# A change to a kernel

A Trainium2 kernel in raw Bass. Each change is traced through the code before it is run; then its result is given, and at the end why.

## The inputs

From the reference program:

~~~python
D_MODEL = 1024
BATCH = 1
SEQ = 256
DEPTH = 2
GROUP_WIDTH = D_MODEL // 4
HEAD_DIM = 64
N_HEADS_GROUP = GROUP_WIDTH // HEAD_DIM
D_MIX = 4 * GROUP_WIDTH
MOBA_BLOCK = 256
MOBA_TOPK = 3
MOBA_Q_CHUNK = 32
MLA_Q_RANK = 192
MLA_KV_RANK = 128
MLA_NOPE = 64
MLA_ROPE = 32
MLA_V = HEAD_DIM
MLA_QK = MLA_NOPE + MLA_ROPE
SB_Q_BLOCK = 128
SSM_HEADDIM = 64
SSM_HEADS = GROUP_WIDTH // SSM_HEADDIM
SSM_GROUPS = 2
SSM_STATE = 64
SSM_CONV = 4
SSM_CHUNK = 128
SSM_XBC = GROUP_WIDTH + 2 * SSM_GROUPS * SSM_STATE
D_FF = 2816
FFN_CONV = 3
ROPE_THETA = 10000.0
ATTN_Q_BLOCK = 128
EPS = 1e-6
MOBA_COLS = 3 * GROUP_WIDTH
MLA_COLS = MLA_Q_RANK + MLA_KV_RANK + MLA_ROPE
SB_COLS = 3 * GROUP_WIDTH
SSM_COLS = GROUP_WIDTH + SSM_XBC + SSM_HEADS
IN_COLS = MOBA_COLS + MLA_COLS + SB_COLS + SSM_COLS
CHUNK = 64
N_META = 16
META_PAD = CHUNK - N_META
A_HEADS = 8
IDX_HEADS = 8
IDX_DIM = 64
DSA_MAX_K = 256
A_QBLK = 64
B_HEADS = 8
B_VDIM = 2 * HEAD_DIM
C_HEADS = 8
C_KV_HEADS = 2
def setup_inputs(seed=0):
    out = dict(first_inputs(seed))
    for name, value in second_inputs(seed + 1).items():
        if name != "x":
            out[name + "_2"] = value
    return out
def setup_inputs(seed=0):
    import zlib
    import numpy as np
    out = dict(_drawn_inputs(seed))
    spreads = {}
    factors = {'ssm_conv_b': 3.555,
     'ffn_conv_b': 2.813,
     'ffn1_norm_2': 3.292,
     'ffn2_norm_2': 3.893,
     'ev_a_q_norm_2': 8.0,
     'ev_a_k_norm_2': 8.0,
     'od_c_q_norm_2': 8.0,
     'od_c_k_norm_2': 8.0,
     'od_c_sinks_2': 8.0,
     'od_d_scale_2': 4.419}
    for name, (base, spread) in spreads.items():
        noise = np.random.default_rng([zlib.crc32(name.encode()), seed]).standard_normal(out[name].shape)
        drawn = base * np.exp(spread * noise) if base else spread * noise
        out[name] = __import__('jax').numpy.asarray(drawn.astype(out[name].dtype))
    for name, factor in factors.items():
        out[name] = (out[name] * factor).astype(out[name].dtype)
    return out
~~~

## The kernel

This version passes the check below. Parts that the changes do not touch are left out, as marked.

~~~python
from collections import namedtuple
from contextlib import ExitStack
import numpy as np
import concourse.bass as bass
from concourse import mybir
F32 = mybir.dt.float32
F32R = mybir.dt.float32r
I32 = mybir.dt.int32
ALU = mybir.AluOpType
ACT = mybir.ActivationFunctionType
AX = mybir.AxisListType
P = 128
D = 1024
KD = D // P
SEQ = 256
META = 16
TT = SEQ + META
DEPTH = 2
FF = 2816
KF = FF // P
NSPLIT = KF + KD
WIN, WOUT = KD * 2 * P, KF * P
HD = 64
TOPK = min(256, SEQ // 4)
# ... lines 25 to 29 left out
RETAINED = [(0, 128), (128, 128), (256, META)]
# ... lines 31 to 37 left out
SIGNALS = '''
# ... lines 39 to 45 left out
    v_ready v_zero kr_ready qk_ready pv_done pv_copied
    sm_qk sm_nb sm_exp sm_p sm_pt sm_ptc
# ... lines 48 to 54 stand in the diff
    def ffn(f):
        nonlocal split
        for j in range(NSPLIT):
            split += 1
# ... lines 59 to 81 left out
    return out
EARLY = (0, 1, 5)
# ... lines 84 to 94 stand in the diff
def columns(widths):
    at, out = 0, {}
# ... lines 97 to 106 left out
CC = columns([("ident", 128), ("ones", 128), ("blk", 128), ("rot", 128), ("rot_mla", 128), ("later", 128),
# ... lines 108 to 153 left out
    for kt, (t0, tl) in enumerate(RETAINED):
# ... lines 155 to 162 left out
    for qt, (t0, tl) in enumerate(KEYS3):
# ... lines 164 to 167 left out
def build_program(nc, wmix, wfi, wfo, wmla, params, consts, masks, xin, positions, out):
    chunks = plan_chunks()
    mix_at = {}
    at = 0
    for source, width, _ in chunks:
        if source[0] == "mix":
            mix_at[source[1]] = at
            at += P * width
    out_at = at
    with ExitStack() as ctx:
# ... lines 178 to 183 stand in the diff
        con = sb("con", [P, CC["end"]])
        mask = sb("mask", [P, 3, TT])
        rstd = sb("rstd", [P, TT])
# ... lines 187 to 193 stand in the diff
                return ffn_ctx.enter_context(nc.sbuf_tensor(name, shape, dt))
            split = sbf("split", [P, 4, WOUT])
            whi, wlo = [split[:, i, :] for i in range(2)], [split[:, 2 + i, :] for i in range(2)]
            Hhi, Hlo = sbf("Hhi", [P, KD, TT]), sbf("Hlo", [P, KD, TT])
            hidhi, hidlo = sbf("hidhi", [P, KF, TT]), sbf("hidlo", [P, KF, TT])
        more = sb("more", [P, 4 * WOUT])
        G = sb("G", [P, 8, TT])
        HP = G
        wm = sb("wm", [P, WM])
        H = sb("H", [P, KD, TT])
        early_at = [t[:].rearrange("p k t -> p (k t)")[:, 0:WIN] for t in (H, G)]
# ... lines 205 to 210 stand in the diff
        IQ, IK = PT[:, 0, :, :], PT[:, 1, 0, :]
        posi = PT[:, 0, 0, 0:SEQ].bitcast(I32)
# ... lines 213 to 217 left out
        cols = small[:, 29:45]
# ... lines 219 to 231 left out
        lane_a = Lane(0, (W0, W1, W2), QK, VP, PT, PB, negmax, rowsum, sinkex)
        wc = (spare(PT_AT + 8 * SEQ, [4, SEQ]), spare(PT_AT + 12 * SEQ, [4, SEQ]), PT[:, 2, :, :])
        lane_mb = Lane(12, wc, QK, VP, PT, PB, negmax, rowsum, None)
        lane_ml = Lane(4, wb, spare(QK_AT, [8, TT]), vb, spare(PT_AT, [2, 4, SEQ]), spare(PB_AT, [4, TT]), small[:, 1:5],
# ... lines 236 to 241 stand in the diff
            place += 4 * (TT - t0)
        lane_b2 = Lane(4, wb, spare(QK_AT, [8, TT]), spare(QK_AT + 8 * TT, [3, 8, P]), ret_pt, None, None, None, None)
        lane_b3 = Lane(4, wb, QK, VP, spare(PT_AT, [3, 4, TT]), spare(PB_AT, [4, TT]), small[:, 1:5], small[:, 5:9],
                       small[:, 9:13])
        SBQ = MIX[:, 8:12, 0:SEQ]
# ... lines 247 to 263 left out
        S = Signals(*[ctx.enter_context(nc.semaphore(n)) for n in SIGNALS.split()])
        def C(name, width, rows=P):
# ... lines 266 to 268 left out
        ident, ones, blk = C("ident", P), C("ones", P), C("blk", P)
        def wat(slot, n, w):
            return wa[:, slot, 0:n * w].rearrange("p (k c) -> p k c", k=n)
        WA = (S.wa0, S.wa1)
# ... lines 273 to 282 left out
        def norm_plan(lane, T, n, src, dst, ms=None, gains=None, rows=P, width=P, one=None, groups=None, rot=None,
                      post=None, scaled=False, sig=shared, tall=None):
            src = lane.at + src if isinstance(src, int) else src
            ms = src if ms is None else lane.at + ms
            groups = tuple(range(n)) if groups is None else groups
            widths = width if isinstance(width, tuple) else (width,)
            return NormPlan(lane, T, n, src, ms, dst, gains, rows, widths, ones if one is None else one, groups, rot,
                            post, scaled, sig, tall or (rows,) * n)
        def per_head(a, n):
            return a.unsqueeze(1).to_broadcast([a.shape[0], n, a.shape[1]])
        def moba_qk(l):
            return norm_plan(lane_mb, SEQ, 4, 0, QK[:, 0:4, 0:SEQ], gains=[A(f"mobaq{l}")] * 2 + [A(f"mobak{l}")] * 2,
                             width=HD, one=blk, rot=rope64, sig=of_moba)
# ... lines 296 to 303 left out
        def mla_qk(l, k):
            return norm_plan((lane_ml, lane_mk)[k], SEQ, 4, 0, lane_ml.QK[0:96, 4 * k:4 * k + 4, 0:SEQ],
                             gains=[A(f"mlak{l}" if k else f"mlaq{l}", 0, 96)] * 4, rows=96, width=96, rot=rope_mla, sig=of_mla)
        def ssm_out(l):
            return norm_plan(lane_ss, SEQ, 2, wb[2][:, 0:2, 0:SEQ], MIX[:, 6:8, 0:SEQ], ms=0,
                             gains=[A(f"ssmg{l}", i) for i in range(2)], width=256, groups=(0, 0), sig=of_ssm)
# ... lines 310 to 316 stand in the diff
            return qk[HD * (h % 2):HD * (h % 2) + HD, t, :]
        def soft1():
# ... lines 319 to 348 left out
        def chunk_counter():
            taken = [0]
            def take(n=1):
                taken[0] += n
                return taken[0] - n
# ... lines 354 to 356 left out
        def _(sp):
            sp.dma_start(X[:, :, META:TT], xin[:, 0:KD * SEQ].rearrange("p (k t) -> p k t", k=KD)).then_inc(S.x_in, 16)
            sp.dma_start(par[:], params).then_inc(S.par_in, 16)
            take = chunk_counter()
# ... lines 361 to 364 left out
            def load_mix(n):
                for _ in range(n):
                    c = take()
                    source, width, _done = chunks[c]
                    slot_free(c)
                    src = wmix[mix_at[source[1]]:mix_at[source[1]] + P * width].rearrange("(p w) -> p w", p=P)
                    sp.dma_start(wa[:, c % 2, 0:width], src).then_inc(WA[c % 2], 16)
            def load_early(f, j):
                sp.dma_start(early_at[j], wfi[f * KF + j]).then_inc(EARLY_IN[j], 16)
            def load_ffn(f):
                early = 2 if f in EARLY else 0
                c = take(NSPLIT - early) - early
                for j in range(early, early + 2):
                    slot_free(c + j)
                    sp.dma_start(wa[:, (c + j) % 2, 0:WIN], wfi[f * KF + j]).then_inc(WA[(c + j) % 2], 16)
                with sp.Fori(0, (KF - 2 - early) // 4) as i:
                    for r in range(4):
                        slot = (c + r) % 2
                        sp.wait_ge(S.w_lo, 4 * i + (NSPLIT * f + early + r + 1))
                        sp.dma_start(wa[:, slot, 0:WIN], wfi[bass.ds(i * 4 + (f * KF + 2 + early + r), 1)].rearrange(
                            "o p w -> (o p) w")).then_inc(WA[slot], 16)
                for j in range(KF - early, KF):
                    slot_free(c + j)
                    sp.dma_start(wa[:, (c + j) % 2, 0:WIN], wfi[f * KF + j]).then_inc(WA[(c + j) % 2], 16)
                for m in range(KD):
                    slot_free(c + KF + m)
                    sp.dma_start(wa[:, (c + m) % 2, 0:WOUT], wfo[f * KD + m]).then_inc(WA[(c + m) % 2], 16)
# ... lines 392 to 397 left out
            sp.dma_start(wa[:, 0, 0:MIX1[0] // 2], first[:, 0:MIX1[0] // 2]).then_inc(S.w_first, 16)
            sp.dma_start(wa[:, 0, MIX1[0] // 2:MIX1[0]], first[:, MIX1[0] // 2:MIX1[0]]).then_inc(WA[0], 16)
# ... lines 400 to 421 left out
            width = 12 * 256
# ... lines 423 to 442 left out
        def _(pe):
            upto, take = counter(), chunk_counter()
            acts, xs, ffns, norms = [4], [0], [0], [0]
            def landed(c):
                pe.wait_ge(WA[c % 2], 16 * (c // 2 + 1))
                return c % 2
            def input_norm(T, bank=0):
                pe.wait_ge(S.sq_sum, upto(S.sq_sum, KD))
                pe.matmul(PS[:, bank, 0:T], ones, sqsum[:, 0:T], start=True, stop=True).then_inc(S.sumsq, 1)
# ... lines 452 to 472 left out
            def tiles(w, cuts, T, src=None, kt=KD, rows=P):
                src = H if src is None else src
                for c0, m, place in cuts:
                    for k in range(kt):
                        if k == 4 and second_half[0] is not None:
                            pe.wait_ge(S.h_ready, second_half[0])
                            second_half[0] = None
                        mm = pe.matmul(places[T][0:m, place, 0:T], w[0:rows, k, c0:c0 + m], src[0:rows, k, 0:T],
                                       start=k == 0, stop=k == kt - 1)
                return mm
            def tokens(w, c0, n, toks, spots, src=None, kt=KD):
                src = H if src is None else src
                for (t0, tl), (bank, at) in zip(toks, spots):
                    for k in range(kt):
                        mm = pe.matmul(PS[0:tl, bank, at:at + n], src[:, k, t0:t0 + tl], w[:, k, c0:c0 + n],
                                       start=k == 0, stop=k == kt - 1)
                return mm
            def use(c, base, n, w):
                assert take() == base + c
                return wat(landed(base + c), n, w)
            def mean_square(q):
                ps, W = places[q.T], q.lane.W
                pe.wait_ge(q.sig.sq, upto(q.sig.sq))
                for i, g in enumerate(q.groups):
                    mm = pe.matmul(ps[0:q.rows, q.ms + g, 0:q.T], q.one[0:q.tall[i], 0:q.rows], W[1][0:q.tall[i], i, 0:q.T],
                                   start=g not in q.groups[:i], stop=g not in q.groups[i + 1:])
                mm.then_inc(q.sig.ms, 1)
                upto(q.sig.rs)
# ... lines 501 to 532 left out
            def mixer1(l):
# ... lines 534 to 648 left out
                for kt in range(2):
                    for n in range(2):
                        c0 = (2 * kt + n) * P
# ... lines 652 to 657 left out
                for kt in range(2):
                    for g in range(2):
                        lo, c0 = HD * g, 256 * kt
# ... lines 661 to 665 left out
                wo = [use(6, base, KD, P * PER1)]
# ... lines 667 to 694 left out
            def attend_scores(a, qt):
# ... lines 696 to 700 left out
                for i, (q, k) in enumerate(a.heads):
# ... lines 702 to 704 left out
                    if i == 1:
                        meta(0)
                        meta(1).then_inc(S.sm_even, 1)
                pe.wait_ge(S.sm_even, upto(S.sm_even))
# ... lines 709 to 728 left out
            def even():
# ... lines 730 to 733 left out
                dsa = [sparse_plan(g) for g in range(2)]
                jobs, visits = [0], [0]
                def fill(name, w=None):
                    f = jobs[0]
                    assert FILL[f][0] == name
# ... lines 739 to 753 stand in the diff
                    if v:
                        pe.wait_ge(S.ix_relu, upto(S.ix_relu))
# ... lines 756 to 767 left out
                def token_parts(w, kt, bank):
                    t0, tl = KEYS3[kt]
                    for j in range(KD):
                        mm = pe.matmul(PS[0:tl, bank, :], H[:, j, t0:t0 + tl], w[:, j, :], start=j == 0, stop=j == 7)
                        if j == 7:
                            mm.then_inc(S.dv_in, 1)
                        if j % 2:
                            yield
                def decay_scores(g, kt):
                    t0, tl = RETAINED[kt]
                    if kt:
                        pe.wait_ge(S.rt_m, upto(S.rt_m))
                    for j in range(4):
                        h = 4 * g + j
                        mm = pe.matmul(PS[0:tl, at + j, 0:TT - t0], half(4 + h // 2, h, lane.QK)[:, t0:t0 + tl],
                                       half(h // 2, h, lane.QK)[:, t0:TT], start=True, stop=True)
                    mm.then_inc(S.rt_s, 1)
                def retained(g):
                    pe.wait_ge(S.rt_m, upto(S.rt_m))
                    for j in range(4):
                        for kt, (t0, tl) in enumerate(RETAINED):
                            mm = pe.matmul(PS[:, at + j, t0:TT], lane.VP[0:tl, kt, 4 * g + j, :], lane.PT[kt][0:tl, j, :],
                                           start=kt == 0, stop=kt == 2)
                    mm.then_inc(S.rt_pv, 1)
                from_gained(use(0, base, KD, 512), [(P * i, P, i) for i in range(4)], TT, 6).then_inc(S.prod_done, 1)
# ... lines 793 to 795 left out
                tokens(w, P, 8, KEYS3, [(5, 0), (5, 8), (5, 16)]).then_inc(S.prod_done, 1)
# ... lines 797 to 808 left out
                for _ in token_parts(wv, 1, 3):
                    logits()
                pe.wait_ge(S.dv_out, 1)
                tokens(wv, 0, 512, KEYS3[2:], [(2, 0)]).then_inc(S.dv_in, 1)
# ... lines 813 to 821 stand in the diff
                for a in dsa:
                    attend_scores(a, 0)
# ... lines 824 to 834 stand in the diff
                    attend_transposes(a, 1)
                fill("rk", w)
# ... lines 837 to 890 stand in the diff
                pe.wait_ge(S.nr_done, upto(S.nr_done))
                for m in range(KD):
                    if m == 4:
                        pe.wait_ge(S.out2_in, 16)
                        wo.append(VP_out)
                    if m == 6:
                        pe.wait_ge(S.out3_in, 16)
# ... lines 898 to 902 left out
            def odd():
# ... lines 904 to 907 left out
                def stream(i):
                    if i >= 2:
                        pe.wait_ge(S.dx_out, i - 1)
                    mm = tiles(wd, [(P * (3 - i), P, 6 + i % 2)], TT)
                    mm.then_inc(S.dx_tile, 1) if i < 3 else mm.then_inc(S.prod_done, 1)
                def window_project(m, ks, first, last):
                    w = wo[m // PER_ODD]
                    for j in ks:
                        c0 = P * (m % PER_ODD)
# ... lines 917 to 920 left out
                from_gained(use(0, base, KD, 512), [(P * i, P, i) for i in range(4)], TT, 6).then_inc(S.prod_done, 1)
# ... lines 922 to 924 left out
                tokens(w, 256, P, KEYS3, [(7, 0), (7, P), (7, 2 * P)]).then_inc(S.prod_done, 1)
# ... lines 926 to 947 left out
                pe.wait_ge(S.pool_y, upto(S.pool_y))
# ... lines 949 to 951 left out
                wo = [use(4, base, KD, P * PER_ODD)]
# ... lines 953 to 955 left out
                pe.wait_ge(S.mix_ready, upto(S.mix_ready))
# ... lines 957 to 968 left out
            def product3(o, hi, lo, xhi, xlo, first, last):
                pe.matmul(o, hi, xhi, start=first, stop=False)
                pe.matmul(o, hi, xlo, start=False, stop=False)
                return pe.matmul(o, lo, xhi, start=False, stop=last)
            def ffn(T, plain=True):
# ... lines 974 to 976 left out
                def pair(i, r, new=False, xhi=Hhi, xlo=Hlo, group=1):
# ... lines 978 to 981 left out
                    hi, lo = (w[r % 2][:, 0:WIN].rearrange("p (k c) -> p k c", k=KD) for w in (whi, wlo))
# ... lines 983 to 1008 left out
                with pe.Fori(0, 2) as i:
                    for r in range(4):
                        pe.wait_ge(S.w_lo, 4 * i + (n + KF + r + 1))
                        pe.wait_ge(S.x_tile, 4 * i + (xs[0] - 4 + r + 1)) if xs[0] >= 4 else None
                        hi, lo = (w[r % 2][:, 0:WOUT].rearrange("p (k c) -> p k c", k=KF) for w in (whi, wlo))
# ... lines 1014 to 1033 left out
        def _(act):
            upto, take = counter(), chunk_counter()
# ... lines 1036 to 1041 left out
            def use_exp_and_ln():
                act.preload_act_table_set("natural_log_exp_and_others")
# ... lines 1044 to 1053 left out
            def round_chunk(c, n, width, i=0):
                slot = c % 2
# ... lines 1056 to 1096 left out
            def soft_exp(a, qt):
                q0, ql = a.tiles[qt]
                pb, keys = a.lane.PB, q0 + ql
# ... lines 1100 to 1112 left out
            def mixer1(l):
# ... lines 1114 to 1137 left out
                act.copy(SBQ, places[SEQ][:, 0:4, :]).then_inc(S.qk_ready, 1)
# ... lines 1139 to 1150 left out
                act.copy(ZS[:, :, 0:SEQ], places[SEQ][:, 12:14, :]).then_inc(S.z_out, 1)
# ... lines 1152 to 1154 left out
                act.activation(ZS[:, :, 0:SEQ], ZS[:, :, 0:SEQ], ACT.Silu).then_inc(S.ssm_xc, 1)
# ... lines 1156 to 1192 left out
            def attend_exp(a, qt):
                ql, keys = KEYS3[qt][1], sum(KEYS3[qt])
# ... lines 1195 to 1209 left out
            def even():
# ... lines 1211 to 1213 left out
                dsa = [sparse_plan(g) for g in range(2)]
                jobs, visits = [0], [0]
                def filled_tile(name):
                    f = jobs[0]
# ... lines 1218 to 1229 stand in the diff
                    jobs[0] += 1
                def relu():
# ... lines 1232 to 1234 left out
                    if v >= 2:
                        act.wait_ge(S.ix_acc, v - 1)
# ... lines 1237 to 1242 stand in the diff
                    relu()
                product(base + 2)
                squares_of(q)
                for _ in range(4):
                    relu()
# ... lines 1248 to 1296 stand in the diff
            def odd():
                base = take(4)
                q, k = qk2(lane_a, "odq", 4, 0, True), qk2(lane_b3, "odk", 2, 4)
                swa = [window_plan(g) for g in range(2)]
                def stream(i):
                    act.wait_ge(S.dx_tile, i + 1) if i < 3 else product(base + 2)
                    act.copy(DX[:, 3 - i, :], PS[:, 6 + i % 2, 0:TT]).then_inc(S.dx_out, 1)
# ... lines 1304 to 1333 left out
            def ffn(T, nxt, conv=None):
# ... lines 1335 to 1337 left out
                def pair(i, r, prepare, first=False):
# ... lines 1339 to 1355 left out
                    act.activation(W2[:, r % 2, 0:T], W1[:, 2 * (r % 2), 0:T], ACT.Silu).then_inc(S.silu_done, 1)
# ... lines 1357 to 1413 left out
        def _(dve):
            upto, take = counter(), chunk_counter()
# ... lines 1416 to 1428 left out
            def input_norm_split(T, t0, gain):
                dve.wait_ge(S.rstd_ready, upto(S.rstd_ready))
                def tiles(j):
                    return (W0, W1)[j // 2][:, 2 * (j % 2):2 * (j % 2) + 2, 0:T]
# ... lines 1433 to 1701 left out
            def even():
# ... lines 1703 to 1708 left out
                dsa = [sparse_plan(g) for g in range(2)]
# ... lines 1710 to 1713 left out
                def weighted_logits():
                    v = visits[0]
                    qt, pair = v // 4, v % 4
                    ql, keys, sc, adm = tile(qt)
# ... lines 1718 to 1723 left out
                        if j == 0:
                            chain(ins)
# ... lines 1726 to 1735 stand in the diff
                    dve.tensor_tensor(out=pk, in0=pk, in1=adm, op=ALU.add).then_inc(S.picked_ready, 1)
                    dve.wait_ge(S.picked_ready, upto(S.picked_ready))
                def values_of(kt):
                    tl = KEYS3[kt][1]
                    dve.wait_ge(S.dv_in, kt + 1)
                    copy_heads(VP, tl, kt, 0, 8, PS[0:tl, (2, 3, 2)[kt], :]).then_inc(S.dv_out, 1)
                def turned_tile(name, i):
                    f = FILL.index((name, i))
                    dve.wait_ge(S.fill_in, f + 1)
                    ins = dve.tensor_tensor(out=wb[1 + (name == "turn_k")][:, i, :], in0=PS[:, f % 2, 0:TT], in1=C("rsin", TT),
                                            op=ALU.mult)
                    ins.then_inc((S.ring0, S.ring1)[f % 2], 1)
                def roped(kk):
# ... lines 1749 to 1751 left out
                    if kk:
                        ins.then_inc(S.ret_ready, 1)
                    else:
                        chain(ins)
                        dve.tensor_tensor(out=x, in0=x, in1=C("rq", 4 * TT).rearrange("p (m t) -> p m t", m=4), op=ALU.mult)
                def decayed(g, kt):
                    t0, tl = RETAINED[kt]
                    dve.wait_ge(S.rt_s, upto(S.rt_s))
                    for j in range(4):
                        c0 = CC["kdec"] + 8 * kt + 4 * g + j
                        ins = dve.scalar_tensor_tensor(out=lane.PT[kt][0:tl, j, :], in0=PS[0:tl, at + j, 0:TT - t0],
                                                       scalar=con[0:tl, c0:c0 + 1], in1=C("tri", TT)[0:tl, 0:TT - t0],
                                                       op0=ALU.mult, op1=ALU.mult)
# ... lines 1765 to 1770 stand in the diff
                product(base)
                dve.tensor_tensor(out=IQ[:, :, :], in0=PS[:, 0:4, 0:TT], in1=per_head(rstd[:, 0:TT], 4),
# ... lines 1773 to 1785 left out
                for _ in range(3):
# ... lines 1787 to 1815 stand in the diff
                for kt, (t0, tl) in enumerate(KEYS3):
# ... lines 1817 to 1821 left out
            def attend_max(a, qt):
                (q0, ql), n, b = KEYS3[qt], P * qt, a.bank
                pb, mk, negmax = a.PB[0:ql, :, 0:META + n], a.masks[0:ql, qt, :], a.negmax[0:ql, :]
                dve.wait_ge(S.sm_qk, upto(S.sm_qk))
                if qt > a.first:
                    dve.wait_ge(S.sm_pt, transposed[a.head0])
                ins = dve.tensor_tensor(out=pb[:, :, 0:META], in0=PS[0:ql, b + 2, 0:4 * META].rearrange("p (h c) -> p h c", h=4),
                                        in1=per_head(mk[:, 0:META], 4), op=ALU.add)
                if n:
                    ins = dve.tensor_tensor(out=pb[:, :, META:META + n], in0=places[SEQ][0:ql, 2 * b:2 * b + 4, 0:n],
                                            in1=per_head(mk[:, META:META + n], 4), op=ALU.add)
                chain(ins)
                chain(dve.tensor_reduce(out=negmax, in_=pb, axis=AX.X, op=ALU.max))
                if a.sink:
                    sk = par[0:ql, PC["sink"] + a.head0:PC["sink"] + a.head0 + 4]
                    chain(dve.scalar_tensor_tensor(out=negmax, in0=negmax, scalar=-HD ** -0.5,
                                                   in1=nsink[0:ql, a.head0:a.head0 + 4], op0=ALU.mult, op1=ALU.min))
                    dve.tensor_tensor(out=a.sinkex[0:ql, :], in0=negmax, in1=sk, op=ALU.add).then_inc(S.sm_nb, 1)
                else:
                    dve.tensor_scalar(negmax, negmax, -HD ** -0.5, None, ALU.mult).then_inc(S.sm_nb, 1)
            def attend_divide(a, qt):
                ql, keys = KEYS3[qt][1], sum(KEYS3[qt])
                pb, rowsum = a.PB[0:ql, :, 0:keys], a.rowsum[0:ql, :]
                dve.wait_ge(S.sm_exp, upto(S.sm_exp))
                if a.sink:
                    chain(dve.tensor_tensor(out=rowsum, in0=rowsum, in1=a.sinkex[0:ql, :], op=ALU.add))
                chain(dve.reciprocal(rowsum, rowsum))
                dve.tensor_tensor(out=pb, in0=pb, in1=rowsum.unsqueeze(2).to_broadcast([ql, 4, keys]),
                                  op=ALU.mult).then_inc(S.sm_p, 1)
                transposed[a.head0] = upto(S.sm_pt)
# ... lines 1852 to 1854 left out
            def pooled_tile(g):
                dve.wait_ge(S.dx_out, 4 - g)
# ... lines 1857 to 1866 left out
                if g == 0:
                    ins.then_inc(S.pool_y, 1)
            def odd():
# ... lines 1870 to 1900 left out
                ins.then_inc(S.mix_ready, 1)
# ... lines 1902 to 1904 left out
            def ffn(T, t0, gain, scale, nxt, conv=None):
# ... lines 1906 to 1914 left out
                def pair(i, r, hi, lo, prepare, first=False):
# ... lines 1916 to 1946 left out
                    dve.tensor_tensor(out=lo, in0=full, in1=hi.bitcast(F32), op=ALU.subtract).then_inc(S.act_done, 1)
# ... lines 1948 to 1957 left out
                with dve.Fori(ahead, KF // 4) as i:
                    for r in range(4):
                        hi, lo = (t[:, bass.ds(4 * i + r, 1), 0:T].rearrange("p o t -> p (o t)") for t in (hidhi, hidlo))
# ... lines 1961 to 2009 left out
def tile_rows(w, rows=P):
    k = w.shape[0] // rows
    out = np.zeros((P, k, w.shape[1]), w.dtype)
    out[:rows] = w.reshape(k, rows, w.shape[1]).transpose(1, 0, 2)
    return out.reshape(P, -1)
def layout_weights(i):
    mix = []
    def add(w, rows=P):
        mix.append(tile_rows(w, rows).ravel())
    for l in range(DEPTH):
# ... lines 2020 to 2029 left out
        for c0 in range(0, D, P * PER1):
            add(i["w_out"][l][:, c0:c0 + P * PER1])
    w = i["ev_w_in_2"][0]
# ... lines 2033 to 2040 stand in the diff
    add(w[:, 0:512])
    add(np.concatenate([w[:, 512:576]] * 2 + [w[:, 576:640]] * 2 + [w[:, 640:768]], 1))
    add(w[:, 768:1280])
    add(i["od_d_mix_2"][0].transpose(1, 0, 2).reshape(P, 512))
    for c0 in range(0, D, P * PER_ODD):
# ... lines 2046 to 2048 left out
    ins = [i["ffn_w_in"][0], i["ffn_w_in"][1], i["ffn1_w_in_2"][0], i["ffn2_w_in_2"][0], i["ffn1_w_in_2"][1], i["ffn2_w_in_2"][1]]
# ... lines 2050 to 2064 left out
    def put(name, a, at=0):
# ... lines 2066 to 2117 left out
~~~

## The check

Each version is built for the chip and then run in the instruction-level simulator with its race detector on. The run must end, and the outputs must be finite and agree with the reference within bounds. A version can fail by a data race, a semaphore race, a deadlock, NaN or inf, wrong values, a read of memory that it has not written, or a refusal by the build. The simulator fills memory that was never written with NaN and refuses most reads of bytes that still belong to an earlier tile.

## Change 1, to the kernel above

~~~diff
--- before.py
+++ after.py
@@ -48,7 +48,7 @@
     sb_z sb_na sb_l sb_sp sb_tail sb_arg sb_e sb_a
     ssm_init ssm_conv ssm_xc ssm_na ssm_l ssm_dt ssm_tr ssm_v ssm_sel ssm_cb ssm_arg ssm_e ssm_m ssm_y
     iq_ready ix_logit ix_relu ix_acc ix_ready iw_ready picked_ready
-    rt_s rt_m rt_pv gate_ready dx_tile dx_out sm_even pool_y fill_in ring0 ring1 ret_ready dv_in dv_out out2_in out3_in mix_ready'''
+    rt_s rt_m rt_pv gate_ready dx_tile dx_out sm_even pool_y ev_hi ev_lo ev_xhi ev_xlo fill_in ring0 ring1 ret_ready dv_in dv_out out2_in out3_in mix_ready'''
 Signals = namedtuple("Signals", SIGNALS)
 def plan_chunks():
     out, mix, products, split = [], 0, 0, 0
@@ -84,11 +84,13 @@
 PER1 = 4
 MIX1 = [KD * 384, KD * 512, KD * 512, KD * 512, KD * 256, KD * 512] + [KD * P * PER1] * (KD // PER1)
 MIX_EVEN = [KD * 512, KD * 136] + [KD * 512] * 9 + [12 * 256] * 2
-FILL = [(name, i) for name, n in (("rq", 4), ("rk", 4), ("v0", 3), ("turn_q", 4), ("turn_k", 4), ("gate0", 4), ("v1", 3),
-                                  ("gate1", 4)) for i in range(n)]
+FILL = [(name, i) for name, cols in (("rq", range(4)), ("rk", range(4)), ("v0", range(4)), ("turn_q", range(4)),
+                                     ("turn_k", range(4)), ("v1", range(4)), ("v0t", range(3)), ("gate0", range(4)),
+                                     ("gate1", range(3)), ("v1t", range(3)), ("gate1", range(3, 4))) for i in cols]
+SPLIT_EVEN = ("rq", "rk", "v0", "v1", "gate0", "gate1")
 def filled(name):
     return ("fill_in", max(f for f, job in enumerate(FILL) if job[0] == name) + 1)
-EVEN_FREE = [None, None, None, ("dv_in", 3), None] + [filled(n) for n in ("rq", "rk", "v0", "gate0", "v1", "gate1")] + [None] * 2
+EVEN_FREE = [None, None, None, ("dv_in", 3), None] + [filled(n) for n in SPLIT_EVEN] + [None] * 2
 PER_ODD = 4
 MIX_ODD = [KD * 512, KD * 384, KD * 512, 4 * 128] + [KD * P * PER_ODD] * (KD // PER_ODD)
 WM = 2 * 384 + 4 * 96 + 256
@@ -178,6 +180,10 @@
         def sb(name, shape, dt=F32):
             return ctx.enter_context(nc.sbuf_tensor(name, shape, dt))
         PS = ctx.enter_context(nc.psum_tensor("PS", [P, 8, 512], F32))
+        def over(name, shape):
+            with ExitStack() as shared_place:
+                return shared_place.enter_context(nc.sbuf_tensor(name, shape, F32R))
+        wa_lo = over("wa_lo", [P, 2, KD * 512])
         wa = sb("wa", [P, 2, KD * 512])
         X = sb("X", [P, KD, TT])
         par = sb("par", [P, PC["end"]])
@@ -187,7 +193,9 @@
         sq = sb("sq", [P, 2, TT])
         sqsum = sb("sqsum", [P, TT])
         W0, W1, W2 = (sb(f"W{i}", [P, 4, TT]) for i in range(3))
+        rope_hi = over("rope_hi", [P, KD * P])
         rope = sb("rope", [P, 4, SEQ])
+        own_hi = sb("own_hi", [P, KD * P], F32R)
         small = sb("small", [P, 64])
         with ExitStack() as ffn_ctx:
             def sbf(name, shape, dt=F32R):
@@ -205,6 +213,9 @@
         picked = sb("picked", [P, 3, TT])
         QK = sb("QK", [P, 8, TT])
         VP = sb("VP", [P, 3, 8, P])
+        with ExitStack() as mix_ctx:
+            mix_ctx.enter_context(nc.sbuf_tensor("mix_head", [P, 4, TT], F32))
+            Elo = mix_ctx.enter_context(nc.sbuf_tensor("Elo", [P, KD, TT], F32R))
         MIX = sb("MIX", [P, 12, TT])
         PT = sb("PT", [P, 3, 4, TT])
         PB = sb("PB", [P, 4, TT])
@@ -236,6 +247,8 @@
                        small[:, 5:9], None)
         lane_mk = lane_ml._replace(at=8, W=wc)
         lane_ss = lane_ml._replace(at=8, W=(wb[2], wb[1], wb[0]))
+        Ehi, RET = Hhi, QK
+        piece_hi = (split[:].rearrange("p a b -> p (a b)")[:, 10 * P * KD:11 * P * KD], own_hi[:], rope_hi[:])
         ret_pt, place = [], QK_AT + 8 * TT + 24 * P
         for t0, _ in RETAINED:
             ret_pt.append(spare(place, [4, TT - t0]))
@@ -310,7 +323,7 @@
         def qk2(lane, name, n, t0, scaled=False):
             return norm_plan(lane, TT, n, 0, QK[:, t0:t0 + n, :], gains=[A(name)] * n, width=HD, one=blk, scaled=scaled)
         def ret_out(g):
-            return norm_plan(lane_b2, TT, 4, 0, MIX[:, 4 + 4 * g:8 + 4 * g, :], width=P, post=G[:, 4 * g:4 * g + 4, :])
+            return norm_plan(lane_b2, TT, 4, 0, RET[:, 4 * g:4 * g + 4, :], width=P, post=RET[:, 4 * g:4 * g + 4, :])
         def soft_plan(lane, T, tiles, heads, masks, scale):
             return SoftPlan(lane, T, tiles, heads, masks, scale)
         def half(t, h, qk=QK):
@@ -739,15 +752,29 @@
                     i, bank = FILL[f][1], f % 2
                     if f >= 2:
                         pe.wait_ge((S.ring0, S.ring1)[bank], f // 2)
-                    if name in ("v0", "v1"):
-                        mm = tokens(w, 0, 512, RETAINED[i:i + 1], [(bank, 0)])
+                    if name in ("v0t", "v1t"):
+                        last = FILL.index((name[:2], 3))
+                        pe.wait_ge((S.ring0, S.ring1)[last % 2], last // 2 + 1)
+                        pe.wait_ge((S.ring0, S.ring1)[1 - last % 2], (last - 1) // 2 + 1)
+                        t0, tl = RETAINED[i]
+                        for h in range(4):
+                            mm = pe.transpose(PS[0:tl, bank, P * h:P * h + P], H[:, 4 * (name == "v1t") + h, t0:t0 + tl], ident)
                     elif name in ("turn_q", "turn_k"):
                         mm = pe.matmul(PS[:, bank, 0:TT], C("rot", P), lane.QK[:, 4 * (name == "turn_k") + i, :], start=True,
                                        stop=True)
                     else:
-                        mm = tiles(w, [(P * i, P, bank)], TT)
+                        n = 4 * SPLIT_EVEN.index(name) + i
+                        pe.wait_ge(S.ev_lo, n + 1)
+                        hi = piece_hi[n % 3].rearrange("p (k c) -> p k c", k=KD)
+                        lo = wa_lo[:, w, KD * P * i:KD * P * (i + 1)].rearrange("p (k c) -> p k c", k=KD)
+                        for k in range(KD):
+                            mm = product3(PS[:, bank, 0:TT], hi[:, k, :], lo[:, k, :], Ehi[:, k, :], Elo[:, k, :], k == 0,
+                                          k == KD - 1)
                     mm.then_inc(S.fill_in, 1)
                     jobs[0] += 1
+                def slot(c):
+                    assert take() == base + c
+                    return (base + c) % 2
                 def logits():
                     v = visits[0]
                     (q0, ql), pair = KEYS3[v // 4], v % 4
@@ -813,9 +840,11 @@
                 pe.wait_ge(S.nr_rs, upto(S.nr_rs, 0))
                 tiles(use(4, base, KD, 512), [(P * i, P, at + i) for i in range(4)], TT).then_inc(S.prod_done, 1)
                 pe.wait_ge(S.ix_relu, upto(S.ix_relu))
-                w = use(5, base, KD, 512)
+                w = slot(5)
+                pe.wait_ge(S.ev_xlo, 1)
                 fill("rq", w)
                 mean_square(k)
+                fill("rq", w)
                 fill("rq", w)
                 pe.wait_ge(S.nr_done, upto(S.nr_done, 2))
                 pe.wait_ge(S.dv_out, 3)
@@ -824,11 +853,11 @@
                 fill("rq", w)
                 for a in dsa:
                     attend_transposes(a, 0)
-                fill("rq", w)
+                w = slot(6)
+                fill("rk", w)
                 for a in dsa:
                     pe.wait_ge(S.sm_ptc, upto(S.sm_ptc))
                     attend_scores(a, 1)
-                w = use(6, base, KD, 512)
                 fill("rk", w)
                 fill("rk", w)
                 for a in dsa:
@@ -837,54 +866,61 @@
                 for a in dsa:
                     pe.wait_ge(S.sm_ptc, upto(S.sm_ptc))
                     attend_scores(a, 2)
-                fill("rk", w)
-                w = use(7, base, KD, 512)
-                fill("v0", w)
+                w = slot(7)
+                for _ in range(3):
+                    fill("v0", w)
                 for a in dsa:
                     attend_transposes(a, 2)
                 fill("v0", w)
                 for a in dsa:
                     pe.wait_ge(S.sm_ptc, upto(S.sm_ptc))
                     attend_values(a)
-                fill("v0", w)
                 for name in ("turn_q", "turn_k"):
                     for _ in range(4):
                         fill(name)
-                w = use(8, base, KD, 512)
-                fill("gate0", w)
-                fill("gate0", w)
+                w = slot(8)
+                for _ in range(3):
+                    fill("v1", w)
                 pe.wait_ge(S.pv_copied, upto(S.pv_copied, 2))
                 pe.wait_ge(S.ret_ready, 1)
                 decay_scores(0, 0)
-                fill("gate0", w)
+                fill("v1", w)
                 decay_scores(0, 1)
+                for _ in range(3):
+                    fill("v0t")
+                w = slot(9)
                 fill("gate0", w)
                 decay_scores(0, 2)
-                w = use(9, base, KD, 512)
-                fill("v1", w)
+                fill("gate0", w)
                 retained(0)
-                fill("v1", w)
+                fill("gate0", w)
+                fill("gate0", w)
                 mean_square(ret_out(0))
-                fill("v1", w)
-                w = use(10, base, KD, 512)
+                w = slot(10)
+                fill("gate1", w)
                 pe.wait_ge(S.nr_rs, upto(S.nr_rs, 0))
-                for kt in range(3):
-                    fill("gate1", w)
-                    decay_scores(1, kt)
+                decay_scores(1, 0)
                 fill("gate1", w)
+                decay_scores(1, 1)
+                fill("gate1", w)
+                decay_scores(1, 2)
+                for _ in range(3):
+                    fill("v1t")
                 retained(1)
+                fill("gate1", w)
+                mean_square(ret_out(1))
                 wo = [use(11, base, 12, 256)]
-                pe.wait_ge(S.ring0, 15)
-                pe.wait_ge(S.ring1, 15)
+                pe.wait_ge(S.ring0, 19)
+                pe.wait_ge(S.ring1, 19)
                 pe.wait_ge(S.nr_done, upto(S.nr_done))
                 def project(m, ks):
                     for j in ks:
-                        mm = pe.matmul(PS[:, m, 0:TT], wo[m // 2][:, j, P * (m % 2):P * (m % 2) + P], MIX[:, j, :],
+                        mm = pe.matmul(PS[:, m, 0:TT], wo[m // 2][:, j, P * (m % 2):P * (m % 2) + P],
+                                       MIX[:, j, :] if j < 4 else RET[:, j - 4, :],
                                        start=j == 0, stop=j == 11)
                     return mm
                 for m in (0, 1):
                     project(m, range(8))
-                mean_square(ret_out(1))
                 wo.append(use(12, base, 12, 256))
                 for m in (2, 3):
                     project(m, range(8))
@@ -1218,12 +1254,14 @@
                     assert FILL[f][0] == name
                     i, bank = FILL[f][1], f % 2
                     act.wait_ge(S.fill_in, f + 1)
-                    if name in ("v0", "v1"):
-                        tl, g = RETAINED[i][1], name == "v1"
+                    if name in ("v0t", "v1t"):
+                        tl, g = RETAINED[i][1], name == "v1t"
                         ins = act.copy(lane.VP[0:tl, i, 4 * g:4 * g + 4, :],
                                        PS[0:tl, bank, :].rearrange("p (h d) -> p h d", h=4))
+                    elif name in ("v0", "v1"):
+                        ins = act.copy(H[:, 4 * (name == "v1") + i, :], PS[:, bank, 0:TT])
                     elif name in ("gate0", "gate1"):
-                        ins = act.activation(G[:, 4 * (name == "gate1") + i, :], PS[:, bank, 0:TT], ACT.Silu)
+                        ins = act.activation(RET[:, 4 * (name == "gate1") + i, :], PS[:, bank, 0:TT], ACT.Silu)
                     else:
                         ins = act.copy(lane.QK[:, 4 * (name == "rk") + i, :], PS[:, bank, 0:TT])
                     ins.then_inc((S.ring0, S.ring1)[bank], 1)
@@ -1237,6 +1275,13 @@
                     act.activation(W0[0:ql, 2 * (v % 2):2 * (v % 2) + 2, 0:q0 + ql], PS[0:ql, 0:2, 0:q0 + ql],
                                    ACT.Relu).then_inc(S.ix_relu, 1)
                     visits[0] += 1
+                def round_piece(n):
+                    c = base + 5 + n // 4
+                    act.wait_ge(WA[c % 2], 16 * (c // 2 + 1))
+                    if n >= 3:
+                        act.wait_ge(S.fill_in, FILL.index((SPLIT_EVEN[(n - 3) // 4], (n - 3) % 4)) + 1)
+                    at = KD * P * (n % 4)
+                    act.copy(piece_hi[n % 3], wa[:, c % 2, at:at + KD * P]).then_inc(S.ev_hi, 1)
                 product(base + 1)
                 act.copy(IK, PS[:, 4, 0:TT]).then_inc(S.ix_ready, 1)
                 for _ in range(4):
@@ -1248,49 +1293,73 @@
                 roots_of(q)
                 for _ in range(4):
                     relu()
+                act.copy(Ehi[:], H[:]).then_inc(S.ev_xhi, 1)
+                for n in range(3):
+                    round_piece(n)
                 product(base + 4)
                 squares_of(k)
                 filled_tile("rq")
+                round_piece(3)
                 roots_of(k)
                 upto(S.nr_done, 2)
                 filled_tile("rq")
+                round_piece(4)
+                filled_tile("rq")
+                round_piece(5)
                 for a in dsa:
                     attend_exp(a, 0)
                 filled_tile("rq")
                 for a in dsa:
                     attend_copies(a, 0)
-                filled_tile("rq")
+                round_piece(6)
+                filled_tile("rk")
+                round_piece(7)
                 for a in dsa:
                     attend_exp(a, 1)
                 filled_tile("rk")
+                round_piece(8)
                 filled_tile("rk")
+                round_piece(9)
                 for a in dsa:
                     attend_copies(a, 1)
                 filled_tile("rk")
+                round_piece(10)
                 for a in dsa:
                     attend_exp(a, 2)
-                filled_tile("rk")
-                filled_tile("v0")
+                for n in range(11, 14):
+                    filled_tile("v0")
+                    round_piece(n)
                 for a in dsa:
                     attend_copies(a, 2)
                 filled_tile("v0")
-                filled_tile("v0")
+                round_piece(14)
                 upto(S.pv_done, 2)
                 jobs[0] += 8
-                for _ in range(4):
+                for n in range(15, 19):
+                    filled_tile("v1")
+                    round_piece(n)
+                for _ in range(3):
+                    filled_tile("v0t")
+                for n in range(19, 21):
                     filled_tile("gate0")
-                use_exp_and_ln()
-                filled_tile("v1")
+                    round_piece(n)
                 act.wait_ge(S.rt_pv, 1)
                 squares_of(ret_out(0))
-                filled_tile("v1")
+                for n in range(21, 23):
+                    filled_tile("gate0")
+                    round_piece(n)
+                use_exp_and_ln()
                 roots_of(ret_out(0))
-                filled_tile("v1")
-                for _ in range(4):
+                filled_tile("gate1")
+                round_piece(23)
+                for _ in range(2):
                     filled_tile("gate1")
-                use_exp_and_ln()
+                for _ in range(3):
+                    filled_tile("v1t")
                 act.wait_ge(S.rt_pv, 2)
                 squares_of(ret_out(1))
+                filled_tile("gate1")
+                use_exp_and_ln()
                 roots_of(ret_out(1))
                 upto(S.nr_done, 2)
                 project_out(TT, 0, "ffn2g0", 2, False)
@@ -1726,10 +1795,17 @@
                     ins.then_inc(S.ix_acc, 1)
                     dve.wait_ge(S.ix_acc, v + 1)
                     visits[0] += 1
-                def pick(qt):
+                def rest_piece(n):
+                    c, at = base + 5 + n // 4, KD * P * (n % 4)
+                    dve.wait_ge(S.ev_hi, n + 1)
+                    dve.tensor_tensor(out=wa_lo[:, c % 2, at:at + KD * P], in0=wa[:, c % 2, at:at + KD * P],
+                                      in1=piece_hi[n % 3].bitcast(F32), op=ALU.subtract).then_inc(S.ev_lo, 1)
+                def pick(qt, between=None):
                     ql, keys, sc, adm = tile(qt)
                     pk = picked[0:ql, qt, 0:keys]
-                    for _ in range(min(TOPK, keys) // 8):
+                    for i in range(min(TOPK, keys) // 8):
+                        if i == 4 and between is not None:
+                            rest_piece(between)
                         chain(dve.max(out=top8[0:ql, :], in_=sc))
                         chain(dve.match_replace(out=sc, in_to_replace=top8[0:ql, :], in_values=sc, imm_value=TAKEN))
                     chain(dve.tensor_scalar(pk, sc, TAKEN / 2, NEG, ALU.is_ge, ALU.mult))
@@ -1765,6 +1841,8 @@
                     ins.then_inc(S.rt_m, 1)
                 def gated(g):
                     r = ret_out(g)
+                    f = FILL.index((f"gate{g}", 3))
+                    dve.wait_ge((S.ring0, S.ring1)[f % 2], f // 2 + 1)
                     chain(normalised(r))
                     dve.tensor_tensor(out=r.dst, in0=r.lane.W[2][:, :, 0:TT], in1=r.post, op=ALU.mult).then_inc(S.nr_done, 1)
                     upto(S.nr_done)
@@ -1787,29 +1865,59 @@
                     weighted_logits()
                 values_of(1)
                 pick(0)
+                dve.wait_ge(S.ev_xhi, 1)
+                dve.tensor_tensor(out=Elo[:], in0=H[:], in1=Ehi[:].bitcast(F32), op=ALU.subtract).then_inc(S.ev_xlo, 1)
                 values_of(2)
                 pick(1)
-                pick(2)
+                pick(2, 0)
+                for n in range(1, 4):
+                    rest_piece(n)
                 normalised(k).then_inc(S.nr_done, 1)
                 upto(S.nr_done, 2)
                 dve.wait_ge(S.nr_done, upto(S.nr_done, 0))
-                for qt in range(3):
-                    for a in dsa:
-                        attend_max(a, qt)
-                    for a in dsa:
-                        attend_divide(a, qt)
+                rest_piece(4)
+                for a in dsa:
+                    attend_max(a, 0)
+                for a in dsa:
+                    attend_divide(a, 0)
+                rest_piece(5)
+                rest_piece(6)
+                for a in dsa:
+                    attend_max(a, 1)
+                for a in dsa:
+                    attend_divide(a, 1)
+                for n in range(7, 10):
+                    rest_piece(n)
+                for a in dsa:
+                    attend_max(a, 2)
+                rest_piece(10)
+                for a in dsa:
+                    attend_divide(a, 2)
+                for n in range(11, 15):
+                    rest_piece(n)
                 for a in dsa:
                     attend_out(a)
                 for name in ("turn_q", "turn_k"):
                     for i in range(4):
                         turned_tile(name, i)
                 roped(0)
+                rest_piece(15)
                 roped(1)
-                for kt in range(3):
-                    decayed(0, kt)
+                rest_piece(16)
+                rest_piece(17)
+                decayed(0, 0)
+                decayed(0, 1)
+                rest_piece(18)
+                decayed(0, 2)
+                rest_piece(19)
+                rest_piece(20)
+                rest_piece(21)
+                rest_piece(22)
                 gated(0)
-                for kt in range(3):
-                    decayed(1, kt)
+                decayed(1, 0)
+                rest_piece(23)
+                decayed(1, 1)
+                decayed(1, 2)
                 gated(1)
                 project_out(TT, 0, "ffn2g0", 2, False)
             def window_values_in():
@@ -2033,8 +2141,10 @@
     b0 = 2120
     add(w[:, 1536:2048])
     add(np.concatenate([w[:, 2048:2112], w[:, 2048:2112], w[:, 2112:2120]], 1))
-    for c0 in (0, 1024, 512, b0, b0 + 512, b0 + 1024, b0 + 2048, b0 + 1536, b0 + 2560):
+    for c0 in (0, 1024, 512):
         add(w[:, c0:c0 + 512])
+    for c0 in (b0, b0 + 512, b0 + 1024, b0 + 1536, b0 + 2048, b0 + 2560):
+        mix.append(np.concatenate([tile_rows(w[:, c:c + P]) for c in range(c0, c0 + 512, P)], 1).ravel())
     for j in range(2):
         add(i["ev_w_out_2"][0][:, 256 * j:256 * j + 256])
     w = i["od_w_in_2"][0]
~~~

### Trace

1. Hunks in order.
- SIGNALS gains `ev_hi ev_lo ev_xhi ev_xlo`.
- `FILL` becomes rq 0-3, rk 4-7, v0 8-11, turn_q 12-15, turn_k 16-19, v1 20-23, v0t 24-26, gate0 27-30, gate1 31-33, v1t 34-36, last gate1 37. `EVEN_FREE` follows `SPLIT_EVEN`.
- Aliases: `wa_lo` over `wa`, `rope_hi` over `rope`, `Elo` over `MIX[:, 4:12]`. `own_hi` is new. `Ehi` is `Hhi`, `RET` is `QK`, and `piece_hi[0]` is the tail of `split`.
- `ret_out` moves from MIX/G to RET.
- PE `fill`: v0t/v1t are transposes of H; projections are split products. The PE order of fills and attention changes.
- ACT: copies v0/v1 into H, gates into RET, adds `round_piece`. DVE: adds `rest_piece`, Elo, and a ring wait in `gated`.
- Host: six weight chunks are laid out in 128-column pieces.

2. Do the aliases fit? `wa_lo` and `wa` are both 2x4096 words. `rope_hi` is 1024 words and `rope` 4x256 = 1024. WOUT = 2816, so `split` has 11264 words and `[10240:11264]` ends exactly at its end. `mix_head` takes 4 tiles and `Elo` the next 8, so MIX's 12 are exact. `own_hi` adds 4 KiB per partition; the full total cannot be formed from the printed lines. `more` has the size of `split`, so G sits on Hhi, and RET now takes the gates that G held. QK_AT and the out3 destination are left out.

3. Are Ehi and Elo written before use? ACT copies `Ehi` from H after 12 relus and `product(base + 2)`, which follows PE products that read H. DVE waits `ev_xhi` 1, then writes Elo. PE waits `ev_xlo` 1 before rq. The later v0 copies into H wait on fills that come after that wait, so the Elo read of H is closed.

4. Do the pieces match? Host order is b0, +512, +1024, +1536, +2048, +2560, that is rq, rk, v0, v1, gate0, gate1, as in `SPLIT_EVEN`. Each piece is 8x128 = 1024 words, and PE slices `KD * P * i`. The operands are F32R, written by ACT `copy` and DVE `tensor_tensor`, the same kind of operand `product3` takes in the feed-forward part.

5. Is piece_hi reuse ordered? Piece 3 reuses buffer 0: `round_piece(3)` waits `fill_in` 1, and that fill waited `ev_lo` 1, so both readers are done. Piece 12 waits piece 9 (v0,1), `fill_in` 10. Piece 23 waits piece 20 (gate1,0), `fill_in` 32, just after ACT drains that tile. In-place `wa_lo` is written after `ev_hi`. Chunk 7 reloads after `fill_in` 4, past all readers of chunk 5.

6. Can the engines block one another?
- First: DVE `rest_piece(3)` needs round 3, which needs rq0, which needs `ev_lo` 1 from `rest_piece(0)` inside `pick(2)`. Closed.
- Middle: rk2 (f=6) needs `ev_lo` 7 and ring0 3. Piece 6 is rounded after `attend_copies(a, 0)` and subtracted before `attend_max(a, 1)`. For v0, f=10 needs `ev_lo` 11; `rest_piece(10)` precedes `attend_divide(a, 2)`, and round 10 precedes `attend_exp(a, 2)`. Closed.
- Last: gate1,3 (f=37) needs `ev_lo` 24; `rest_piece(23)` follows `decayed(1, 0)` and needs only gate1,0 drained. No cycle appears.

7. Do job counts agree? PE issues rq 4, rk 1+2+1, v0 3+1, turns 8, v1 3+1, v0t 3, gate0 4, gate1 3, v1t 3, gate1 1, totalling 38. ACT runs the same order with `jobs[0] += 8` for the turns. The final waits of 19 on each ring equal 19 even and 19 odd jobs.

8. Are the transposes' inputs ready? For v0t, last = 11: ring1 6 and ring0 6 cover v0. For v1t, last = 23: both rings 12. H is therefore complete before each transpose. Four fp32 transposes fill 512 columns of one bank and none of them accumulates, so the bit-clearing over a bank that the Trainium skill's PSUM page describes does no harm here.

9. Are the transposed values in `lane.VP` before `retained(0)`? ACT writes them in `filled_tile("v0t")` and increments the rings. After v0t (f=24,25,26) PE runs gate0 f=27, waiting ring1 `27//2` = 13, which covers f=25. It then runs f=28, waiting ring0 14, which covers f=24 and 26. `retained(0)` follows both, so this closes on those two ring waits.

10. Is the same true before `retained(1)`? PE issues v1t f=34, 35, 36 and then `retained(1)` directly. The ring waits reached are: f=34, ring0 17 (through f=32); f=35, ring1 17 (through f=33); f=36, ring0 18 (through f=34). So only f=34, kt = 0, is known drained. The copies of f=35 and f=36 into `lane.VP[0:tl, i, 4:8, :]` are not.

11. Does another wait cover them? `retained` is printed in full; its sole wait is `pe.wait_ge(S.rt_m, upto(S.rt_m))`. That increment comes from DVE's `decayed(1, 2)`, which waits `rt_s` from `decay_scores(1, 2)`, issued before any v1t transpose. DVE's latest wait on ACT before that point is ev_hi for piece 23, which ACT increments before the v1t copies. Hence nothing orders ACT's copies for kt = 1 and 2 before the matmuls reading `lane.VP[0:tl, kt, 4 * g + j, :]`. The next ring wait, for f=37, comes after `retained(1)`, and even it asks ring1 18, only f=35.

12. Could timing hide it? After transpose f=36, PE goes straight on to the first head's kt = 0, 1 and 2 matmuls. ACT must still see `fill_in` 37 and copy 16 rows out of PSUM. The engines run independently, as the Trainium skill's architecture overview states; PE queue order says nothing about ACT's write. The same SBUF bytes are written by ACT and read by PE unordered, and no schedule adds the missing edge.

13. Remaining places: `gated(1)` waits ring1 19 (f=37), covering the RET gate write. `decayed(1, 0)` rewrites `lane.PT` after `gated(0)`, which follows roots on data from `retained(0)`. `project` reads RET after `nr_done`. These hold.

14. The missing edge before `retained(1)` is the one fault found and holds on every schedule. Stale values could also give wrong numbers, but the race detector should report the ACT-write/PE-read pair first.

Verdict before the run: it fails with a data race (chance of passing: 5 in 100).

### Result

The version failed with a data race.

~~~text
RaceCondition: Single-core race (core 0)
READ(more) without proper synchronization with prior op WRITE(more) which is Activation instruction #598, but this READ is only synchronized with Activation instructions through #597.
Prior Instruction I-9262 : ACT TensorCopy wait:S[fill_in]>=36 out=[dt.float32@more_set+6976:[[11264, 128], [1, 512]]] in=[dt.float32@PS_set+512:[[4096, 128], [1, 512]]]  update:S[ring1]++1
Current Instruction I-5048 :  PE Matmult out=[dt.float32@PS_set+2176:[[4096, 128], [1, 144]]] in=[dt.float32@more_set+9600:[[11264, 128], [1, 144]], dt.float32@more_set+6976:[[11264, 128], [1, 128]]] start_tensor_calc=False stop_tensor_calc=False tile_size=(128, 128) tile_position=(0, 0) 
~~~

## Trying a fix

Steps 10 and 11 found it. The message's ACT write #598, waiting `fill_in` 36, is the f=35 copy to more+6976, updating `ring1`. PE reads it in `retained(1)` knowing ACT only through #597, f=34. Copies f=35 and f=36 need `ring1` 18 and `ring0` 19 waited on first.

~~~diff
--- before.py
+++ after.py
@@ -907,4 +907,6 @@
                 for _ in range(3):
                     fill("v1t")
+                pe.wait_ge(S.ring0, 19)
+                pe.wait_ge(S.ring1, 18)
                 retained(1)
                 fill("gate1", w)
~~~

Rings 19 and 18 count the copies through f=36 and f=35, so all three `v1t` tiles have landed. ACT makes those copies before its wait on `rt_pv` 2, so the new waits close no cycle, and f=37 is issued after them. `retained(0)` already has `ring1` 13 and `ring0` 14. The risk left is a second fault behind the first one, in the unprinted destination of the `out3_in` load or the late use of RET. Chance of passing: 86 in 100.

The patched version passed the check.

The pass confirms that the two waits before `retained(1)` close the reported race and that no second fault shows in this check; it was not run on a chip. The patch cures the fault and keeps all of change 1. It gives up the overlap of that product's start with ACT's last two `v1t` copies. `retained(0)` needs no mending, but its order rests on the `gate0` fills at f=27 and f=28.

## Why change 1 failed

The rule, from the Trainium skill's architecture overview, is that one engine's read of another engine's write needs a semaphore between them. In the original kernel four gate1 fills stood between v1 and `retained(1)`: the first two waited ring0 13 and ring1 13, which covered the v1 copies. On a chip the matmul could read old `VP` bytes, since the engines run independently (not run).

The trace in hindsight. The cause was right. Steps 10 and 11 decided it, and the reported pair is f=35 against kt=1, as predicted; f=36 against kt=2 was equally unordered, though the run stopped before naming it. The ring, `ev_lo` and `fill_in` counts of steps 5 to 10 recount correctly. Step 13's claim that `gated(0)` follows the roots rests on `normalised`, whose lines are left out, and the space total of step 2 also depends on left-out lines. No second fault was named. The patched version, which keeps the split pieces and aliases, clears those for this check.

To carry over. When jobs in a shared PSUM ring are reordered, check that each reader of a drained tile still has a wait covering the last drain: a fill's wait on its own bank's ring covers jobs only up to the one two places earlier, so the final two jobs before a consumer are uncovered unless another wait, direct or through a third engine, orders their drains first.
